# A change to a kernel

A Trainium2 kernel in raw Bass. Each change is traced through the code before it is run; then its result is given, and at the end why.

## The inputs

From the reference program:

~~~python
D_MODEL = 1024
BATCH = 1
SEQ = 1024
DEPTH = 1
DEC_BATCH = 1
DEC_SEQ = 32
PAST_LEN = 2048
CHUNK = 64
N_META = 16
Q_BLOCK = 128
EPS = 1e-6
NEG = -1e30
MLA_HEADS = 8
QK_NOPE = 64
QK_ROPE = 32
V_DIM = 64
Q_LORA = 256
KV_LORA = 128
ROPE_BASE = 10000.0
ATTN_SCALE = (QK_NOPE + QK_ROPE) ** -0.5
MLA_DIM = MLA_HEADS * V_DIM
MLA_COLS = Q_LORA + KV_LORA + QK_ROPE
RWKV_HEADS = 8
RWKV_HEAD = 64
RWKV_DIM = RWKV_HEADS * RWKV_HEAD
DECAY_LORA = 64
AAA_LORA = 64
GATE_LORA = 128
LNX_EPS = 64e-5
RWKV_COLS = 3 * RWKV_DIM + DECAY_LORA + AAA_LORA + GATE_LORA
IN_COLS = MLA_COLS + RWKV_COLS
MIX_DIM = MLA_DIM + RWKV_DIM
D_FF = -(-8 * D_MODEL // (3 * 256)) * 256
kernel_name = 'hymba_mla_rwkv7_streaming_step'
~~~

The reference program's inputs, by name, type and shape:

~~~text
x_prompt: float32 [1, 1024, 1024]
x_sample: float32 [1, 32, 1024]
cache_kv_latent: float32 [1, 2048, 128]
cache_k_rope: float32 [1, 2048, 32]
state_wkv: float32 [1, 8, 64, 64]
state_shift: float32 [1, 1792]
meta_tokens: float32 [16, 1024]
norm_mix_g: float32 [1024]
w_in: float32 [1024, 2208]
q_norm_g: float32 [256]
w_q_up: float32 [256, 768]
kv_norm_g: float32 [128]
w_kv_up: float32 [128, 1024]
qn_nope_g: float32 [64]
qn_rope_g: float32 [32]
kn_nope_g: float32 [64]
kn_rope_g: float32 [32]
attn_out_g: float32 [512]
mu_shift: float32 [1792]
w0: float32 [512]
w2: float32 [64, 512]
a0: float32 [512]
a2: float32 [64, 512]
g2: float32 [128, 512]
k_k: float32 [512]
k_a: float32 [512]
r_k: float32 [8, 64]
lnx_g: float32 [512]
lnx_b: float32 [512]
w_out: float32 [1024, 1024]
norm_ffn_g: float32 [1024]
w_gate: float32 [1024, 2816]
w_up: float32 [1024, 2816]
w_down: float32 [2816, 1024]
~~~

## The kernel

This version passes the check below. Parts that the changes do not touch are left out, as marked.

~~~python
import numpy as np
from contextlib import ExitStack
import concourse.bass as bass
from concourse import mybir
F32 = mybir.dt.float32
ALU = mybir.AluOpType
ACT = mybir.ActivationFunctionType
AX = mybir.AxisListType
P = 128
D = 1024
KD = D // P
SEQ, META, SAMPLE, PAST = 1024, 16, 32, 2048
CHUNK = 64
TILES = SEQ // P + 1
SAMPLE_ROW = CHUNK
H = 8
NOPE, ROPE, VD = 64, 32, 64
QKD = NOPE + ROPE
QL, KVL = 256, 128
MLA = QL + KVL + ROPE
RW = 512
# ... lines 22 to 28 left out
TOK = SEQ + SAMPLE
# ... lines 30 to 35 left out
DECAY = float(np.exp(np.float64(-0.5)))
ATTN_SCALE = float(QKD) ** -0.5
NEG = -1e30
LEVELS = (2, 4, 8, 16, 32)
VEC = {}
_at = 0
for _n, _w in (("q_norm_g", QL), ("kv_norm_g", KVL), ("kn_rope_g", ROPE), ("qn_nope_g", NOPE), ("qn_rope_g", ROPE),
               ("kn_nope_g", NOPE), ("mu_shift", RCOLS), ("w0", RW), ("a0", RW), ("k_k", RW), ("k_a", RW),
               ("r_k", RW), ("lnx_g", RW), ("lnx_b", RW)):
    VEC[_n] = (_at, _w)
    _at += _w
VECS = _at
CON = {}
_at = 0
for _n, _w in (("ident", P), ("one", 1), ("cum_inc", P), ("cum_exc", P), ("chunk", 2), ("b_mask", 2 * CHUNK),
               ("k_mask", 2 * CHUNK), ("eye", CHUNK), ("first", CHUNK), ("own", 2), ("levels", len(LEVELS) * CHUNK), ("live", 1),
               ("inv3", 3), ("inv24", 24), ("minus_half", 24), ("rope", TILES * 4 * ROPE // 2)):
# ... lines 53 to 55 left out
def constants():
    c = np.zeros((P, CONS), np.float32)
    def put(name, value):
        a, w = CON[name]
        c[:, a:a + w] = np.asarray(value, np.float32).reshape(P, w)
    row = np.arange(P)
    same = row[:, None] // CHUNK == row[None, :] // CHUNK
    put("ident", np.eye(P))
    put("one", np.ones((P, 1)))
    put("cum_inc", np.where(same & (row[:, None] <= row[None, :]), -DECAY, 0.0))
    put("cum_exc", np.where(same & (row[:, None] < row[None, :]), -DECAY, 0.0))
    put("chunk", np.where(row[:, None] // CHUNK == np.arange(2)[None, :], -DECAY, 0.0))
    i, t = (row % CHUNK)[:, None], np.arange(CHUNK)[None, :]
    pair = (i % 2 == 0) & (t == i + 1)
    put("b_mask", np.concatenate([pair, i <= t], 1))
    put("k_mask", np.concatenate([i < t, i <= t], 1))
    put("eye", i == t)
    put("own", row[:, None] // CHUNK == np.arange(2)[None, :])
    put("first", (i % 2 == 1) & (t == i - 1))
    put("levels", np.concatenate([(i // s % 2 == 1) & (t // s == i // s - 1) for s in LEVELS], 1))
    put("live", (row < META) | ((row >= SAMPLE_ROW) & (row < SAMPLE_ROW + SAMPLE)))
    put("inv3", np.broadcast_to([1 / QL, 1 / KVL, 1 / ROPE], (P, 3)))
    put("inv24", np.broadcast_to([1 / NOPE] * 16 + [1 / ROPE] * 8, (P, 24)))
    put("minus_half", np.full((P, 24), -0.5))
    half = ROPE // 2
    inv = np.float32(10000.0) ** (-np.arange(half, dtype=np.float32) / np.float32(half))
    pos = np.zeros((TILES, P), np.float32)
    pos[0, :META] = np.arange(META)
    pos[0, SAMPLE_ROW:SAMPLE_ROW + SAMPLE] = PAST + np.arange(SAMPLE)
    pos[1:] = (META + np.arange(SEQ)).reshape(TILES - 1, P)
    ang = pos.T[:, :, None] * inv[None, None, :]
    cos, sin = np.cos(ang), np.sin(ang)
    put("rope", np.concatenate([cos, cos, sin, -sin], 2).reshape(P, -1))
    return c
def bcast(ap, axis, n):
    shape = list(ap.shape)
    shape.insert(axis, n)
    return ap.unsqueeze(axis).broadcast_to(shape)
def layer_inputs(nc, g, io, phase):
# ... lines 95 to 103 left out
    wq = sb("wq", [P, QL // P, H * QKD])
    wkv = sb("wkv", [P, H * (NOPE + VD)])
    k_new = sb("k_new", [QKD, H, SAMPLE])
    q_new = sb("q_new", [QKD, H, SAMPLE])
    vec = sb("vec", [P, VECS])
# ... lines 109 to 116 left out
    krn = sb("krn", [P, 3, ROPE])
    kr = sb("kr", [P, ROPE])
# ... lines 119 to 123 left out
    g_cols = sb("g_cols", [P, 2])
    g_q = sb("g_q", [P, 1])
    tab_q = sb("tab_q", [P, 2, ROPE])
# ... lines 127 to 134 left out
    qts = area[0:QKD, 1536:2560].rearrange("p (h n) -> p h n", h=H)
    kts = area[0:QKD, 2816:3840].rearrange("p (h n) -> p h n", h=H)
# ... lines 137 to 169 left out
    SS_ = sb("state_s", [P, 4, CHUNK])
    both = psum[:, 512:1536].rearrange("p (a x) -> p a x", a=2)
# ... lines 172 to 174 left out
    CT, HQ, LAST = PAST // P, H * SAMPLE, TILES - 1
    def split(ap, *widths):
        at = [sum(widths[:i]) for i in range(len(widths) + 1)]
        return [ap[:, at[i]:at[i + 1]] for i in range(len(widths))]
    flat = lambda t: t[:, :, :].rearrange("p k n -> p (k n)")
    cT, krc, qa, r8 = split(flat(wsl[0]), CT * P, CT * ROPE, HQ, CT * 8)
    wT, krT, sqa, sqb, qr, ones = split(flat(wsl[1]), H * P, CT // 4 * P, RW, RW, HQ, P)
# ... lines 182 to 184 left out
    cT, krc, r8, wT = (x.rearrange("p (t n) -> p t n", n=n) for x, n in ((cT, P), (krc, ROPE), (r8, 8), (wT, P)))
    krT, cn = krT.rearrange("p (t n) -> p t n", n=P), cn.rearrange("p (t n) -> p t n", n=KVL + 1)
    sqs = [sqa, sqb]
    diag, pcs = (x.rearrange("p (f n) -> p f n", f=2) for x in (diag, pcs))
    sc = area[:, 0:CT * HQ].rearrange("p (t n) -> p t n", n=HQ)
    TOP, SPREAD, MIXED, TURNED, HEADS, OUT = range(1, 7)
    banks_a, banks_b, bank_c = [pb[0], pb[4]], [pb[6], pb[7]], pb[5]
    groups = [(a, min(a + 4, CT + 1)) for a in range(0, CT + 1, 4)]
    def score(a, b):
        return sc[:, a:b, :] if a < CT else sc_new.unsqueeze(1)
    def v_(name):
        a, w = VEC[name]
        return vec[:, a:a + w]
    def c_(name, rows=slice(0, P)):
        a, w = CON[name]
        return con[rows, a:a + w]
    v_rows = io.v.rearrange("t p h d -> (t p) h d")
    ident = c_("ident")
    heads = lambda ap: ap.rearrange("p (h n) -> p h n", h=H)
    eye8 = bcast(c_("eye"), 1, H)
    half = ROPE // 2
    n_lv = len(LEVELS)
    names = """x_in0 x_in1 con_in s_loaded x_squared xs_ok x_scaled ssq_ps mean_ok rstd_ok ip_ps p_ok sh_in
        lat_ssq st3_ms st3_ok lat_ok kr_ok latT_ps latT_ok xl_ok xk_ok xr_ok xv_ok lw_ok sg_e sg_ok loraT_ps loraT_ok lora_ps
        z_ok az_ok z_e a_e sig_ok a_ok up_ps sqk_ok sqq_ok v_ok kr96_ok gate_ok st24_ms st24_ok k96_ok q96_ok kT_ps qT_ps kts_ok qts_ok
        kkr_ok kksq_ok n8_ms n8_ok kk_ok kka_ok keff_ok rk_ok bon_ok cum_ps rR_e kK_e eA_ok kA_ok pc_ok R_ok A_ok B_ok K_ok
        XT_ps XT_act XT_dve G1_ps G2_ps Lraw_ok E_ok D_ok GBm_ok GKm_ok Ls_ok T1_ps T1_ok ED_ps GKV_ps GKV_ok AT_ps AT_ok W_ps W_ok
        SA_ps SA_ok dS_ps S_ok Y_ps bonv_ok yc_ok ysq_ok v8_ms v8_ok gate_ps rw_ok rwT_ps rwT_ok
        st_lat st_kv st_rw st_end init_ok w_sl0 w_sl1 w_sl2 dve_run act_run pool_run dve_once act_once pool_once
        cache_in cnew_in wT_ps wT_ok qn_ps qa_ok qr_ok krT_ps krT_ok kn_ps sq_ok red_ok ms_ok r_ok s_ps
        s1_ok sc_ok ct_ps ct_ok new_ok fill mx_ok end_ps top_ok diag_ok sub_ok e_ok inv_ok pcn_ok pct_ok
        asq_ok am_ok ar_ok as_ok at_ok""".split()
    s = {n: sem(n) for n in names}
    def tab(t):
        a = CON["rope"][0] + t * 2 * ROPE
        return con[:, a:a + 2 * ROPE]
    class Run:
        def __init__(self, engine, name):
            self.e, self.sem, self.n = engine, s[name], 0
        def __call__(self, ins):
            self.n += 1
            ins.then_inc(self.sem, 1)
            self.e.wait_ge(self.sem, self.n)
    def shifted(t):
        return 112 + 48 * t
    block = phase.block()
    @block.sync
    def _(sp):
        sp.dma_start(xt[0][:, :, :], io.x_tiles[0]).then_inc(s["x_in0"], 16)
        sp.dma_start(gmix[:, :], io.g_mix).then_inc(s["con_in"], 16)
        sp.dma_start(con[:, :], io.con).then_inc(s["con_in"], 16)
        for n in range(SLOTS):
            sp.dma_start(wsl[n][:, :, :], io.w_in[n]).then_inc(s[f"w_sl{n}"], 16)
# ... lines 238 to 245 stand in the diff
        def shift(f):
            b = f % 2
            pr, sh = proj[b][:, MLA:], mixed[b]
            sp.wait_ge(s["p_ok"], f * IPC + IPC)
            if f == 0:
                sp.wait_ge(s["init_ok"], 1)
                sp.dma_start(proj[b][P - 1:P, MLA:], proj[b][META - 1:META, MLA:]).then_inc(s["sh_in"], 16)
                for a in (0, CHUNK):
                    sp.dma_start(sh[a + 16:a + CHUNK, :], pr[a + 15:a + CHUNK - 1, :]).then_inc(s["sh_in"], 16)
                    sp.dma_start(sh[a + 1:a + 16, :], pr[a:a + 15, :]).then_inc(s["sh_in"], 16)
                sp.dma_start(sh[CHUNK:CHUNK + 1, :], io.state_shift).then_inc(s["sh_in"], 16)
                sp.dma_start(io.shift_s, pr[SAMPLE_ROW + SAMPLE - 1:SAMPLE_ROW + SAMPLE, :]).then_inc(s["sh_in"], 16)
                return
            if f >= 2:
                sp.wait_ge(s["Y_ps"], f - 1)
                sp.wait_ge(s["bonv_ok"], f - 1)
            sp.wait_ge(s["sh_in"], shifted(f - 1))
            sp.dma_start(sh[16:, :], pr[15:P - 1, :]).then_inc(s["sh_in"], 16)
            sp.dma_start(sh[1:16, :], pr[0:15, :]).then_inc(s["sh_in"], 16)
            sp.dma_start(sh[0:1, :], proj[1 - b][P - 1:P, MLA:]).then_inc(s["sh_in"], 16)
        def sample_loads():
            sp.dma_start(krc, io.cache_kr.rearrange("a n d -> n a d")).then_inc(s["cache_in"], 16)
            for i in range(4):
                sp.dma_start(cT[:, 4 * i:4 * i + 4, :], io.cache_c[4 * i:4 * i + 4].rearrange("a c n -> c a n")
                             ).then_inc(s["cache_in"], 16)
            sp.dma_start(g_at, io.g_attn).then_inc(s["cache_in"], 16)
            sp.wait_ge(s["fill"], 3)
            sp.wait_ge(s["st_lat"], 64)
            sp.dma_start(cn[0:SAMPLE, CT, 0:KVL], io.c_s).then_inc(s["cnew_in"], 16)
        def step(t):
            f = t + 1
            if f < TILES:
                shift(f)
                if f == LAST:
                    sample_loads()
                if f + 2 < TILES:
                    sp.wait_ge(s["ip_ps"], f * IPC + IPC)
                    sp.dma_start(xt[f % 2][:, :, :], io.x_tiles[f + 2]).then_inc(s[f"x_in{f % 2}"], 16)
            if t >= 1:
                store_rw(t - 1)
            if f < TILES:
                sp.wait_ge(s["kr_ok"], f + 1)
                if f == 0:
                    sp.dma_start(io.c_p[0:META, :], lat[0:META, QL:]).then_inc(s["st_lat"], 16)
                    sp.dma_start(io.kr_p[0:META, :], kr[0:META, :]).then_inc(s["st_lat"], 16)
                    sp.dma_start(io.c_s, lat[SAMPLE_ROW:SAMPLE_ROW + SAMPLE, QL:]).then_inc(s["st_lat"], 16)
                    sp.dma_start(io.kr_s, kr[SAMPLE_ROW:SAMPLE_ROW + SAMPLE, :]).then_inc(s["st_lat"], 16)
                else:
                    a = f * P + META - P
                    sp.dma_start(io.c_p[a:a + P, :], lat[:, QL:]).then_inc(s["st_lat"], 16)
                    sp.dma_start(io.kr_p[a:a + P, :], kr[:, :]).then_inc(s["st_lat"], 16)
# ... lines 297 to 312 left out
        for out, S in ((io.wkv_s, SS_), (io.wkv_p, SP_)):
# ... lines 314 to 322 left out
    def _(pe):
# ... lines 324 to 408 left out
        def transposes_k(f):
# ... lines 410 to 414 left out
            for h in range(H):
                last = pe.transpose(pb[4 + h // 4][0:QKD, h % 4 * P:(h % 4 + 1) * P], k96[:, h, :], ident)
            last.then_inc(s["kT_ps"], 1)
        def transposes_q(f):
# ... lines 419 to 421 left out
            for h in range(H):
                last = pe.transpose(pb[6 + h // 4][0:QKD, h % 4 * P:(h % 4 + 1) * P], q96[:, h, :], ident)
# ... lines 424 to 434 left out
        def transposes_x(f):
# ... lines 436 to 438 left out
            for kind, (buf, ok) in enumerate(((aA[f % 2], "A_ok"), (rR, "R_ok"), (aB[f % 2], "B_ok"), (kK[f % 2], "K_ok"))):
# ... lines 440 to 517 left out
        def state_in(t, c):
            S = SS_ if t == 0 and c == 1 else SP_
# ... lines 520 to 525 left out
            else:
                pe.wait_ge(s["init_ok"], 1)
# ... lines 528 to 535 left out
        def state_close(t, c):
            S = SS_ if t == 0 and c == 1 else SP_
# ... lines 538 to 562 left out
        def sample_setup(t, i):
# ... lines 564 to 580 left out
            else:
                pe.wait_ge(s["krT_ok"], 1)
                for h in range(H):
                    w = slice(h * SAMPLE, (h + 1) * SAMPLE)
                    mm(pb[0][:, w], wT[0:NOPE, h, :], q_new[0:NOPE, h, :])
# ... lines 586 to 589 left out
        def sample_keys(t, k):
# ... lines 591 to 600 left out
                pe.wait_ge(s["sq_ok"], k - 1)
            mm(A[:, :], cT[:, k, :], wkv[:, :].rearrange("p (h n) -> p h n", h=H)[:, :, 0:NOPE]).then_inc(s["kn_ps"], 1)
            if k < 2:
                pe.wait_ge(s["D_ok"], LAST * n_lv + 1)
            else:
                pe.wait_ge(s["sc_ok"], k - 1)
            mm(B[:, 0:HQ], cT[:, k, :], qa)
            r = slice(32 * (k % 4), 32 * (k % 4) + 32)
            mm(B[:, HQ:], krT[r, k // 4, :], qr[r, :]).then_inc(s["s_ps"], 1)
            if k % 4 == 3:
                i = k // 4
                if i:
                    pe.wait_ge(s["ct_ok"], i)
                else:
                    pe.wait_ge(s["rwT_ok"], LAST)
                for x in range(4):
                    last = pe.transpose(bank_c[:, x * P:(x + 1) * P], cT[:, 4 * i + x, :], ident)
                last.then_inc(s["ct_ps"], 1)
        def sample_top():
            pe.wait_ge(s["ct_ok"], CT // 4)
            pe.wait_ge(s["mx_ok"], CT + 1)
            for f in range(2):
                last = pe.transpose(bank_c[:, f * P:(f + 1) * P], mx[:, f * P:(f + 1) * P], ident)
            last.then_inc(s["end_ps"], 1)
            pe.wait_ge(s["diag_ok"], 2)
            for f in range(2):
                last = mm(banks_b[0][:, f * P:(f + 1) * P], ones, diag[:, f, :])
            last.then_inc(s["end_ps"], 1)
        def sample_mix():
            pe.wait_ge(s["sq_ok"], CT)
            pe.wait_ge(s["cnew_in"], 16)
            for i, (a, b) in enumerate(groups):
                pe.wait_ge(s["e_ok"], i + 1)
                for k in range(a, b):
                    for f in range(2):
                        last = mm(banks_a[f][:, 0:KVL + 1], score(k, k + 1)[:, 0, f * P:(f + 1) * P], cn[:, k, :], k == 0, k == CT)
            last.then_inc(s["end_ps"], 1)
        def sample_heads():
            pe.wait_ge(s["pcn_ok"], 2)
            for f in range(2):
                last = pe.transpose(bank_c[:, f * P:(f + 1) * P], pcs[:, f, :], ident)
            last.then_inc(s["end_ps"], 1)
            pe.wait_ge(s["pct_ok"], 1)
            for h in range(H):
                last = mm(banks_b[0][0:SAMPLE, h * VD:(h + 1) * VD], pcT[:, h * SAMPLE:(h + 1) * SAMPLE],
                          wkv[:, h * P + NOPE:(h + 1) * P])
            last.then_inc(s["end_ps"], 1)
            pe.wait_ge(s["as_ok"], 1)
            for j in range(4):
                last = pe.transpose(banks_b[1][:, j * SAMPLE:(j + 1) * SAMPLE], at_s[:, j * P:(j + 1) * P], ident[0:SAMPLE, 0:SAMPLE])
            last.then_inc(s["end_ps"], 1)
        pe.wait_ge(s["con_in"], 32)
# ... lines 653 to 659 stand in the diff
        transposes_lat(0)
        F(4)
        transposes_lora(0)
        F(2)
        lora(0)
        F(2)
        up(0)
        F(4)
        F(2)
        transposes_k(0)
        F(2)
        transposes_q(0)
        ssq(2, F)
        F(2)
        cum(0)
        F(2)
        transposes_x(0)
        F(2)
        scores_b(0)
        F.rest()
        scores_k(0)
        for t in range(TILES):
            f = t + 1
            F = Fill(t + 2)
            level_t(t, 0)
            F(2)
            sample_setup(t, 0)
            sample_keys(t, 0)
            level_ed(t, 0)
            sample_keys(t, 1)
            F(2)
            transposes_lat(f)
            level_t(t, 1)
            if t:
                transposes_rw(t - 1)
            F(2)
            sample_setup(t, 1)
            sample_keys(t, 2)
            level_ed(t, 1)
            F(1)
            transposes_lora(f)
            sample_keys(t, 3)
            level_t(t, 2)
            lora(f)
            F(1)
            sample_keys(t, 4)
            level_ed(t, 2)
            up(f)
            sample_setup(t, 2)
            sample_keys(t, 5)
            level_t(t, 3)
            F(2)
# ... lines 712 to 755 left out
    def _(act):
# ... lines 757 to 774 left out
        def squares_lat(f):
# ... lines 776 to 783 left out
            act.activation(junk[:, 0:ROPE], pr[:, QL + KVL:MLA], ACT.Square, accum_out=st3[:, 2:3]).then_inc(s["lat_ssq"], 1)
# ... lines 785 to 795 left out
            if f >= TILES:
                return
            xm = mixed[f % 2]
            act.wait_ge(s["xl_ok"], f + 1)
            run(act.activation(lw[:, 0:LORA], xm[:, 3 * RW:3 * RW + LORA], ACT.Tanh))
            copy(lw[:, LORA:P], xm[:, 3 * RW + LORA:3 * RW + P]).then_inc(s["lw_ok"], 1)
            act.activation(sg, xm[:, 3 * RW + P:], ACT.Tanh, scale=0.5).then_inc(s["sg_e"], 1)
        def lora_out(f):
            if f >= TILES:
                return
            act.wait_ge(s["loraT_ps"], f + 1)
            copy(loraT[f % 2][:, :], pb[6][:, 0:2 * P]).then_inc(s["loraT_ok"], 1)
        def sigmoids(f):
            if f >= TILES:
                return
            act.wait_ge(s["z_ok"], f + 1)
            act.activation(sig[:, :], sig[:, :], ACT.Tanh, scale=0.5).then_inc(s["z_e"], 1)
            act.wait_ge(s["az_ok"], f + 1)
            act.activation(av[:, :], av[:, :], ACT.Tanh, scale=0.5).then_inc(s["a_e"], 1)
        def key_squares(f):
            if f >= TILES:
                return
            act.wait_ge(s["kkr_ok"], f + 1)
            act.activation(tmp[:, :], kk[:, :], ACT.Square).then_inc(s["kksq_ok"], 1)
        def growth(f):
            if f >= TILES:
                return
            act.wait_ge(s["sig_ok"], f + 1)
            act.activation(aA[f % 2][:, :], sig[:, :], ACT.Exp, scale=DECAY).then_inc(s["eA_ok"], 1)
        def up_out(f):
            if f >= TILES:
                return
            act.wait_ge(s["up_ps"], f + 1)
            kv = [four(pb[4 + i][:, :]) for i in range(2)]
            qp = [four(pb[6 + i][:, 0:384]) for i in range(2)]
            run(act.activation(sqk[:, 0:4, :], kv[0][:, :, 0:NOPE], ACT.Square))
            act.activation(sqk[:, 4:8, :], kv[1][:, :, 0:NOPE], ACT.Square).then_inc(s["sqk_ok"], 1)
            run(act.activation(sqq[:, 0:4, :], qp[0], ACT.Square))
            act.activation(sqq[:, 4:8, :], qp[1], ACT.Square).then_inc(s["sqq_ok"], 1)
            run(copy(vst[:, 0:4, :], kv[0][:, :, NOPE:]))
            copy(vst[:, 4:8, :], kv[1][:, :, NOPE:]).then_inc(s["v_ok"], 1)
            act.wait_ge(s["kr_ok"], f + 1)
            copy(k96[:, :, NOPE:], bcast(kr[:, :], 1, H)).then_inc(s["kr96_ok"], 1)
        def keys_out(f):
            if f >= TILES:
                return
            act.wait_ge(s["kT_ps"], f + 1)
            run(copy(kts[:, 0:4, :], four(pb[4][0:QKD, :])))
            copy(kts[:, 4:8, :], four(pb[5][0:QKD, :])).then_inc(s["kts_ok"], 1)
        def queries_out(f):
            if f >= TILES:
                return
# ... lines 848 to 853 stand in the diff
                last.then_inc(s["act_once"], 1)
                act.wait_ge(s["act_once"], 1)
                copy(k_new[:, :, :], kts[:, :, SAMPLE_ROW:SAMPLE_ROW + SAMPLE]).then_inc(s["act_once"], 1)
                last = copy(q_new[:, :, :], qts[:, :, SAMPLE_ROW:SAMPLE_ROW + SAMPLE])
            last.then_inc(s["qts_ok"], 1)
        def decays(f):
            if f >= TILES:
                return
            act.wait_ge(s["cum_ps"], f + 1)
            act.activation(kK[f % 2][:, :], pb[4][:, :], ACT.Exp, scale=-1.0).then_inc(s["kK_e"], 1)
            act.activation(rR[:, :], pb[4][:, :], ACT.Exp).then_inc(s["rR_e"], 1)
            act.activation(pc[f % 2][:, :], pb[6][:, 0:8], ACT.Exp).then_inc(s["pc_ok"], 1)
        def x_out(f):
            if f >= TILES:
                return
            act.wait_ge(s["XT_ps"], f + 1)
            run(copy(XT[:, 0], pb[4][:, :].rearrange("p (a n) -> p a n", a=4)))
            copy(XT[:, 1], pb[5][:, :].rearrange("p (a n) -> p a n", a=4)).then_inc(s["XT_act"], 1)
        def l_out(f):
            if f >= TILES:
                return
            act.wait_ge(s["G1_ps"], f + 1)
            run(copy(Lraw[:, 0::2, :], four(pb[6][:, 0:256])))
            copy(Lraw[:, 1::2, :], four(pb[7][:, 0:256])).then_inc(s["Lraw_ok"], 1)
        def e_out(t, i):
            act.wait_ge(s["ED_ps"], t * n_lv + i + 1)
            copy(by_pair(Em), y_ps).then_inc(s["E_ok"], 1)
        def values_out(t):
            act.wait_ge(s["GKV_ps"], t + 1)
            act.wait_ge(s["ED_ps"], t * n_lv + n_lv)
            copy(GKV[:, :, :], heads(pb[3][:, :])).then_inc(s["GKV_ok"], 1)
        def absorbed(t):
            act.wait_ge(s["AT_ps"], t + 1)
            copy(AT, psum[:, 512:1536].rearrange("p (c x) -> p c x", c=2)[:, :, 0:256].rearrange("p c (j n) -> p c j n", j=4)).then_inc(s["AT_ok"], 1)
        def y_square(t):
            act.wait_ge(s["yc_ok"], t + 1)
            if t:
                act.wait_ge(s["rw_ok"], t)
            act.activation(ysq[:, :], yb[:, :], ACT.Square).then_inc(s["ysq_ok"], 1)
        def gate_out(t):
            act.wait_ge(s["gate_ps"], t + 1)
            act.wait_ge(s["v8_ms"], t + 1)
            copy(ysq[:, :], pb[3][:, :]).then_inc(s["gate_ok"], 1)
        def sample_setup(t, i):
            if t != LAST - 1:
                return
            if i < 2:
                act.wait_ge(s["wT_ps"], i + 1)
                copy(wT[:, 4 * i:4 * i + 4, :], four(pb[0][:, :])).then_inc(s["wT_ok"], 1)
            else:
                act.wait_ge(s["krT_ps"], 1)
                copy(krT, pb[0][:, :].rearrange("p (i n) -> p i n", i=CT // 4)).then_inc(s["krT_ok"], 1)
                for r in (slice(0, 32), slice(64, 96)):
                    copy(qr[r, :], q_new[NOPE:, :, :].rearrange("p h n -> p (h n)")).then_inc(s["qr_ok"], 1)
# ... lines 908 to 920 left out
        def sample_weights():
            for i, (a, b) in enumerate(groups):
# ... lines 923 to 1001 left out
    def _(pool):
        run = Run(pool, "pool_run")
        tt = pool.tensor_tensor
# ... lines 1005 to 1047 left out
        def keys(f):
            if f >= TILES:
                return
            pool.wait_ge(s["xk_ok"], f + 1)
            tt(kk[:, :], mixed[f % 2][:, k_cols], v_("k_k"), ALU.mult).then_inc(s["kkr_ok"], 1)
        def key_norms(f):
            if f >= TILES:
                return
            rsqrt(n8[:, :], n8[:, :], "n8_ok", "n8_ms", f, 8)
        def qk_norms(f):
            if f >= TILES:
                return
            rsqrt(st24[:, :], st24[:, :], "st24_ok", "st24_ms", f, 24)
        def lat_norms(f):
            if f >= TILES:
                return
            rsqrt(st3[:, :], st3[:, :], "st3_ok", "st3_ms", f, 3)
        def products(f):
            if f >= TILES:
                return
            xm = mixed[f % 2]
            pool.wait_ge(s["a_ok"], f + 1)
            pool.wait_ge(s["kk_ok"], f + 1)
            pool.wait_ge(s["keff_ok"], f + 1)
            tt(av[:, :], av[:, :], kk[:, :], ALU.mult).then_inc(s["kka_ok"], 1)
            pool.wait_ge(s["xr_ok"], f + 1)
            run(tt(tmp[:, :], xm[:, r_cols], v_("r_k"), ALU.mult))
            tt(tmp[:, :], tmp[:, :], keff[:, :], ALU.mult).then_inc(s["rk_ok"], 1)
        def receptance(f):
            if f >= TILES:
                return
            pool.wait_ge(s["A_ok"], f + 1)
            tt(rR[:, :], rR[:, :], mixed[f % 2][:, r_cols], ALU.mult).then_inc(s["R_ok"], 1)
        def bonus(t):
            pool.wait_ge(s["bon_ok"], t + 1)
            if t:
                pool.wait_ge(s["rw_ok"], t)
            run(tt(heads(bv[:, :]), heads(mixed[t % 2][:, v_cols]), bcast(b8[t % 2][:, :], 2, CHUNK), ALU.mult))
            tt(bv[:, :], bv[:, :], v_("lnx_b"), ALU.add).then_inc(s["bonv_ok"], 1)
        def sample_fill(t):
            if t != LAST - 1:
                return
            pool.wait_ge(s["ip_ps"], TILES * IPC)
            pool.memset(cn[:, CT, :], 0.0).then_inc(s["fill"], 1)
            pool.memset(ones, 1.0).then_inc(s["fill"], 1)
            pool.wait_ge(s["fill"], 2)
            pool.memset(cn[:, :, KVL:], 1.0).then_inc(s["fill"], 1)
        def sample_norms(t, first, n):
            if t != LAST:
                return
            for k in range(first, first + n):
                pool.wait_ge(s["ms_ok"], k + 1)
# ... lines 1100 to 1112 stand in the diff
        keys(0)
        key_norms(0)
        mixes_v(0)
        qk_norms(0)
        products(0)
        pool.wait_ge(s["p_ok"], IPC)
        square_x(2)
        row_factor(2)
        receptance(0)
        level_mask(0, 0)
        level_mask(0, 1)
        for t in range(TILES):
            f = t + 1
            sample_fill(t)
            lat_norms(f)
            level_mask(t, 2)
            sample_norms(t, 0, 2)
            mixes_r(f)
            level_mask(t, 3)
            sample_norms(t, 2, 2)
            keys(f)
            mixes_v(f)
            level_mask(t, 4)
            key_norms(f)
            qk_norms(f)
            products(f)
            square_x(t + 3)
            bonus(t)
            sample_norms(t, 4, 12)
            receptance(f)
            row_factor(t + 3)
            level_mask(f, 0)
            level_mask(f, 1)
            rsqrt(v8[:, :], v8[:, :], "v8_ok", "v8_ms", t, 8)
        pool.wait_ge(s["am_ok"], 1)
        tt(norm[0:SAMPLE, :], norm[0:SAMPLE, :], c_("minus_half")[0:SAMPLE, 0:1], ALU.pow).then_inc(s["ar_ok"], 1)
    @block.vector
    def _(dve):
        run = Run(dve, "dve_run")
        tt, ts, stt = dve.tensor_tensor, dve.tensor_scalar, dve.scalar_tensor_tensor
        red = lambda out, in_: dve.tensor_reduce(out, in_, AX.X, ALU.add)
        four = lambda bank: bank.rearrange("p (h n) -> p h n", h=4)
        def named(ins, name, value):
            ins.then_inc(s[name], 1)
            dve.wait_ge(s[name], value)
        def x_sum(p):
            if p >= TILES:
                return
            dve.wait_ge(s["x_squared"], p + 1)
            if p:
                dve.wait_ge(s["ssq_ps"], p)
            red(xs[:, :], xsq[:, :, :].rearrange("p k n -> p n k")).then_inc(s["xs_ok"], 1)
# ... lines 1165 to 1186 left out
        def rope_key(f):
# ... lines 1188 to 1192 left out
            run(tt(krn[:, 1, :], krn[:, 0, :], tb[:, 0:ROPE], ALU.mult))
            run(tt(krn[:, 2, :], krn[:, 0, :], tb[:, ROPE:], ALU.mult))
# ... lines 1195 to 1226 left out
        def rates(f):
# ... lines 1228 to 1231 left out
            if f == 0:
                last.then_inc(s["dve_once"], 1)
                dve.wait_ge(s["dve_once"], 2)
# ... lines 1235 to 1238 left out
        def qk_sums(f):
# ... lines 1240 to 1244 left out
            run(red(st24[:, 8:16], sqq[:, :, 0:NOPE]))
            run(red(st24[:, 16:24], sqq[:, :, NOPE:]))
# ... lines 1247 to 1258 left out
        def keys(f):
# ... lines 1260 to 1264 left out
            run(tt(k96[:, 0:4, 0:NOPE], kv[0][:, :, 0:NOPE], bcast(st24[:, 0:4], 2, NOPE), ALU.mult))
            named(tt(k96[:, 4:8, 0:NOPE], kv[1][:, :, 0:NOPE], bcast(st24[:, 4:8], 2, NOPE), ALU.mult), "k96_ok", f + 1)
        def queries(f):
# ... lines 1268 to 1270 left out
            for i in range(2):
                run(tt(q96[:, 4 * i:4 * i + 4, 0:NOPE], qp[i][:, :, 0:NOPE], bcast(st24[:, 8 + 4 * i:12 + 4 * i], 2, NOPE), ALU.mult))
                run(tt(q96[:, 4 * i:4 * i + 4, NOPE:], qp[i][:, :, NOPE:], bcast(st24[:, 16 + 4 * i:20 + 4 * i], 2, ROPE), ALU.mult))
            rot = q96[:, :, NOPE:]
# ... lines 1275 to 1284 left out
        def decayed_bk(f):
# ... lines 1286 to 1289 left out
            if f == 0:
                ts(kK[b][:, :], kK[b][:, :], c_("live"), None, ALU.mult).then_inc(s["dve_once"], 1)
                dve.wait_ge(s["dve_once"], 3)
# ... lines 1293 to 1341 left out
        def state_out(t, c):
            S = SS_ if t == 0 and c == 1 else SP_
# ... lines 1344 to 1368 left out
        def sample_setup(t):
            if t != LAST - 1:
                return
            dve.wait_ge(s["ip_ps"], TILES * IPC)
            for r in (slice(32, 64), slice(96, 128)):
                dve.tensor_copy(qr[r, :], q_new[NOPE:, :, :].rearrange("p h n -> p (h n)")).then_inc(s["qr_ok"], 1)
            named(dve.memset(sc_new, NEG), "new_ok", 1)
            dve.wait_ge(s["qn_ps"], 1)
            dve.tensor_copy(qa, pb[0][:, 0:HQ]).then_inc(s["qa_ok"], 1)
            named(dve.tensor_copy(sc_new[0:SAMPLE, :], pb[0][0:SAMPLE, HQ:]), "new_ok", 2)
            named(dve.tensor_copy(mx, sc_new), "mx_ok", 1)
        def sample_scores(t, k):
            if t != LAST:
                return
            if k < CT:
                if k == 0:
                    dve.wait_ge(s["st_kv"], kv_stored(TILES))
                dve.wait_ge(s["sq_ok"], k + 1)
                named(red(r8[:, k, :], heads(sqs[k % 2])), "red_ok", k + 1)
                ts(r8[:, k, :], r8[:, k, :], 1.0 / NOPE, EPS, ALU.mult, ALU.add).then_inc(s["ms_ok"], 1)
            if k:
                k, B = k - 1, banks_b[(k - 1) % 2]
                dve.wait_ge(s["s_ps"], k + 1)
                dve.wait_ge(s["r_ok"], k + 1)
                named(tt(heads(sc[:, k, :]), heads(B[:, 0:HQ]), bcast(r8[:, k, :], 2, SAMPLE), ALU.mult), "s1_ok", k + 1)
                named(tt(sc[:, k, :], sc[:, k, :], B[:, HQ:], ALU.add), "sc_ok", k + 1)
                named(tt(mx, mx, sc[:, k, :], ALU.max), "mx_ok", k + 2)
        def sample_top():
            dve.wait_ge(s["end_ps"], TOP)
            named(dve.tensor_reduce(top, bank_c[:, 0:2 * P].rearrange("p (f n) -> p f n", f=2), AX.X, ALU.max), "top_ok", 1)
            for f in range(2):
                ts(diag[:, f, :], ident, top[:, f:f + 1], None, ALU.mult).then_inc(s["diag_ok"], 1)
        def sample_weights():
            dve.wait_ge(s["end_ps"], SPREAD)
            for a, b in groups:
                tt(score(a, b), score(a, b), bcast(banks_b[0][:, 0:HQ], 1, b - a), ALU.subtract).then_inc(s["sub_ok"], 1)
        def sample_heads():
            dve.wait_ge(s["end_ps"], MIXED)
            for f in range(2):
                dve.reciprocal(inv[:, f:f + 1], banks_a[f][:, KVL:KVL + 1]).then_inc(s["inv_ok"], 1)
            dve.wait_ge(s["inv_ok"], 2)
            for f in range(2):
                ts(pcs[:, f, :], banks_a[f][:, 0:KVL], inv[:, f:f + 1], None, ALU.mult).then_inc(s["pcn_ok"], 1)
            dve.wait_ge(s["end_ps"], TURNED)
            dve.tensor_copy(pcT, bank_c[:, 0:HQ]).then_inc(s["pct_ok"], 1)
            dve.wait_ge(s["asq_ok"], 1)
            ts(norm[0:SAMPLE, :], norm[0:SAMPLE, :], 1.0 / MLA_OUT, EPS, ALU.mult, ALU.add).then_inc(s["am_ok"], 1)
            dve.wait_ge(s["ar_ok"], 1)
            ts(at_s, banks_b[0][0:SAMPLE, :], norm[0:SAMPLE, 0:1], None, ALU.mult).then_inc(s["as_ok"], 1)
            dve.wait_ge(s["end_ps"], OUT)
            dve.wait_ge(s["cache_in"], 96)
            tt(g.mix_s[:, :, :], banks_b[1][:, 0:P].rearrange("p (j n) -> p j n", j=4), bcast(g_at, 2, SAMPLE), ALU.mult
               ).then_inc(s["at_ok"], 1)
# ... lines 1422 to 1429 stand in the diff
        lats(0)
        rope_key(0)
        mix_lora(0)
        mix_key(0)
        lora_add(0)
        key_norm(0)
        rates(0)
        qk_sums(0)
        key_mods(0)
        keys(0)
        queries(0)
        x_sum(2)
        row_mean(2)
        decayed_a(0)
        decayed_bk(0)
        bonus_sum(0)
        x_out(0)
        masks_b(0)
        masks_k(0)
        for t in range(TILES):
            f = t + 1
            level_t(t, 0)
            sample_scores(t, 0)
            lat_means(f)
            if t:
                y_out(t - 1)
            lats(f)
            level_d(t, 0)
            sample_scores(t, 1)
            rope_key(f)
            level_t(t, 1)
            sample_scores(t, 2)
            mix_lora(f)
            level_d(t, 1)
            sample_scores(t, 3)
            mix_key(f)
            level_t(t, 2)
            sample_scores(t, 4)
            lora_add(f)
            level_d(t, 2)
            sample_scores(t, 5)
            key_norm(f)
            rates(f)
            level_t(t, 3)
            sample_scores(t, 6)
            qk_sums(f)
            level_d(t, 3)
            sample_scores(t, 7)
            key_mods(f)
            level_t(t, 4)
            sample_scores(t, 8)
            keys(f)
# ... lines 1482 to 1510 left out
def prompt_attention(nc, g, io, phase):
# ... lines 1512 to 1518 left out
    at = [sum(SEQ - q for q in first[:k]) for k in range(TILES + 1)]
# ... lines 1520 to 1529 left out
    ones = sb("ones", [P, P])
    g_attn = sb("g_attn", [P, 4])
    ident = con[:, CON["ident"][0]:CON["ident"][0] + P]
    one = con[:, CON["one"][0]:CON["one"][0] + 1]
# ... lines 1534 to 1539 left out
    through = [max(u for u, (kt, _, _) in enumerate(units_b) if kt <= k) + 1 for k in range(TILES)]
# ... lines 1541 to 1571 left out
    def _(sp):
        def load_qk(head):
            b = head % 4
            sp.dma_start(qT[b][0:QKD, :], io.qT[:, head, :]).then_inc(s[f"qk_in{b}"], 16)
            sp.dma_start(kT[b][0:QKD, :], io.kT[:, head, :]).then_inc(s[f"qk_in{b}"], 16)
# ... lines 1577 to 1599 left out
    def _(pe):
        def maxima(head):
            b = head % 4
            pe.wait_ge(s[f"qk_in{b}"], head // 4 * 32 + 32)
            for u, (t, _, x, y, _) in enumerate(units_a):
# ... lines 1605 to 1609 left out
                pe.matmul(bank(pos)[:, 0:y - x], qT[b][0:QKD, t * P:(t + 1) * P], kT[b][0:QKD, x:y], start=True, stop=True
# ... lines 1611 to 1620 left out
        def weights(head):
            b = head % 4
            pe.wait_ge(s["r_ok"], head * NR + NR)
            for u, (k, x, y) in enumerate(units_b):
# ... lines 1625 to 1645 left out
        def sums(pair):
            pe.wait_ge(s["ones_ok"], 1)
            pe.wait_ge(s["tot_ok"], 2 * pair + 2)
            for half in range(2):
                pe.wait_ge(s["raw_ok"], 2 * pair + half + 1)
                for a in range(2):
                    last = pe.matmul(pb[6 + half][64 * a:64 * a + 64, :], ones[:, 0:64], tot[a][:, half * HALF:half * HALF + HALF],
# ... lines 1653 to 1676 left out
        for t in range(QT_N):
            pe.wait_ge(s["diag_ok"], t + 1)
            last = pe.matmul(pb[6 + t // 4][:, t % 4 * P:(t % 4 + 1) * P], ones[:, :], diag[:, t, :], start=True, stop=True)
# ... lines 1680 to 1682 left out
    def _(act):
        def rows(head):
            for u in range(NR):
                act.wait_ge(s["r_ps"], head * NR + u + 1)
                act.activation(qT[head % 4][QKD:QKD + 1, u * 512:(u + 1) * 512], bank(pos_r(head, u))[0:1, :], ACT.Copy
                               ).then_inc(s["r_ok"], 1)
        def weights(head):
            p = pT[head % 2]
            for u, (k, x, y) in enumerate(units_b):
# ... lines 1692 to 1694 left out
                if x == first[k]:
                    steps = [80] if k == 0 else [16, 80] if k < QT_N else [16]
                    parts = [(x + CHUNK * i, x + CHUNK * i + CHUNK, n) for i, n in enumerate(steps)]
# ... lines 1698 to 1729 left out
    def _(pool):
# ... lines 1731 to 1763 left out
        for b in range(4):
            fix(qT[b][QKD:P, :], 0.0)
            fix(kT[b][QKD:P, :], 0.0)
            fix(kT[b][QKD:QKD + 1, :], 1.0)
# ... lines 1768 to 1770 left out
        pool.memset(ones[:, :], 1.0).then_inc(s["ones_ok"], 1)
# ... lines 1772 to 1781 left out
    def _(dve):
        def maxima(head):
            for u, (t, slot, x, y, end) in enumerate(units_a):
# ... lines 1785 to 1822 left out
def tail(nc, g, io, phase):
# ... lines 1824 to 1840 left out
    ones = hid_[:, 6 * TOK:6 * TOK + P]
# ... lines 1842 to 1872 left out
    def _(sp):
# ... lines 1874 to 1896 left out
        for n, (nh, j) in enumerate(DOWN):
# ... lines 1898 to 1938 left out
    def _(pe):
# ... lines 1940 to 1949 left out
        def row_sums():
            pe.wait_ge(s["acc_ok"], KD)
            for t, w in enumerate(width):
                last = pe.matmul(pb[6][0:w, t:t + 1], acc[:, t * P:t * P + w], ones[:, 0:1], start=True, stop=True)
            last.then_inc(s["ssq_ps"], 1)
        def row_factors():
            pe.wait_ge(s["diag_ok"], TT_)
            for t, w in enumerate(width):
                last = pe.matmul(pb[4 + t // 4][:, t % 4 * P:t % 4 * P + w], ones[0:w, :], diag[0:w, t, 0:w], start=True, stop=True)
# ... lines 1959 to 2010 left out
        for n, (nh, j) in enumerate(DOWN):
# ... lines 2012 to 2085 left out
        tt = pool.tensor_tensor
# ... lines 2087 to 2120 left out
    def _(dve):
        tt, stt = dve.tensor_tensor, dve.scalar_tensor_tensor
# ... lines 2123 to 2126 left out
        dve.memset(ones, 1.0).then_inc(s["zero"], 1)
# ... lines 2128 to 2208 left out
        for n, (nh, j) in enumerate(DOWN):
# ... lines 2210 to 2258 left out
    def __exit__(self, *a):
        return self.ctx.__exit__(*a)
    def sb(self, name, shape):
        return self.ctx.enter_context(self.nc.sbuf_tensor(name, shape, F32))
    def block(self):
        return self.ctx.enter_context(self.nc.Block())
class Shared:
    pass
def nc_bank_run(g, first, n):
    return g.psum[:, 512 * first:512 * (first + n)]
def hybrid_layer(nc, io):
    with ExitStack() as ctx:
        g = Shared()
        taken = []
        def take(name):
            taken.append(nc.alloc_semaphore(name=name))
            return taken[-1]
        g.sem = take
        psum = ctx.enter_context(nc.psum_tensor("psum", [P, 8 * 512], F32))
        g.psum = psum
        g.pb = [psum[:, 512 * i:512 * (i + 1)] for i in range(8)]
        g.con = ctx.enter_context(nc.sbuf_tensor("con", [P, CONS], F32))
        with Phase(nc) as early:
            g.mix_s = early.sb("mix_s", [P, 4, SAMPLE])
            with Phase(nc) as phase:
                layer_inputs(nc, g, io, phase)
            nc.clear_and_free_semaphores(taken)
            nc.all_engine_barrier()
            g.mixT = early.sb("mixT", [P, KD, TOK])
            for part in (prompt_attention, tail):
                with Phase(nc) as phase:
                    part(nc, g, io, phase)
def kernel(**inputs):
    import concourse.bacc as _bacc
    from concourse.bass_utils import run_bass_kernel_spmd as _run
    a = {n: np.asarray(v) for n, v in inputs.items()}
    T = np.ascontiguousarray
    rows = np.zeros((TILES * P, D), np.float32)
    rows[0:META] = a["meta_tokens"]
    rows[SAMPLE_ROW:SAMPLE_ROW + SAMPLE] = a["x_sample"][0]
    rows[P:] = a["x_prompt"][0]
    pairs = np.zeros((P, 4, P), np.float32)
    for h in range(H):
        r = slice(CHUNK * (h % 2), CHUNK * (h % 2) + CHUNK)
        pairs[r, h // 2, r] = a["state_wkv"][0, h].T
    ext = {
        "x_tiles": T(rows.reshape(TILES, P, KD, P).transpose(0, 3, 2, 1)),
        "x_cols": T(np.concatenate([a["x_prompt"][0], a["x_sample"][0]]).T.reshape(KD, P, TOK)),
        "w_in": T(a["w_in"].reshape(KD, P, IPC, IPW).transpose(2, 1, 0, 3)),
        "g_mix": T(a["norm_mix_g"].reshape(KD, P).T),
        "con": constants(),
        "vec": np.concatenate([a[n].reshape(-1) for n in VEC]),
# ... lines 2311 to 2317 stand in the diff
        "cache_c": T(a["cache_kv_latent"][0].reshape(PAST // P, P, KVL).transpose(0, 2, 1)),
        "cache_kr": a["cache_k_rope"][0].reshape(PAST // P, P, ROPE),
        "g_attn": T(a["attn_out_g"].reshape(4, P).T),
        "g_ffn": T(a["norm_ffn_g"].reshape(KD, P).T),
        "w_out": T(a["w_out"].reshape(KD, P, KD, P).transpose(2, 1, 0, 3)),
        "w_gate": T(a["w_gate"].reshape(KD, P, FB, P).transpose(2, 1, 0, 3)),
        "w_up": T(a["w_up"].reshape(KD, P, FB, P).transpose(2, 1, 0, 3)),
        "w_down": T(a["w_down"].reshape(FB, P, KD, P).transpose(2, 1, 0, 3)),
    }
    outs = {
        "y": (KD, P, TOK), "c_p": (KEYS, KVL), "kr_p": (KEYS, ROPE), "wkv_p": (P, 4, CHUNK), "shift_p": (1, RCOLS),
        "c_s": (SAMPLE, KVL), "kr_s": (SAMPLE, ROPE), "wkv_s": (P, 4, CHUNK), "shift_s": (1, RCOLS),
    }
    scratch = {"kT": (H, QKD, KEYS), "qT": (H, QKD, SEQ), "v": (TILES, P, H, VD), "rwT": (4, P, TILES * P)}
    nc = _bacc.Bacc("TRN2", target_bir_lowering=False, num_devices=1)
    io = Shared()
    arrays = {}
    io.x_tiles = None
    handles = {}
    for n, v in ext.items():
        arrays["in_" + n] = v
        handles[n] = nc.dram_tensor("in_" + n, v.shape, F32, kind="ExternalInput").ap()
    for n, v in outs.items():
        handles[n] = nc.dram_tensor("out_" + n, v, F32, kind="ExternalOutput").ap()
    for n, v in scratch.items():
        handles[n] = nc.dram_tensor("scratch_" + n, v, F32, kind="Internal").ap()
    handles["kT"] = handles["kT"].rearrange("h d n -> d h n")
    handles["qT"] = handles["qT"].rearrange("h d n -> d h n")
    handles["rwT"] = handles["rwT"].rearrange("j p n -> p j n")
    vars(io).update(handles)
    hybrid_layer(nc, io)
    r = _run(nc, [arrays], core_ids=[0]).results[0]
    def state(x):
        return T(x.reshape(2, CHUNK, 4, CHUNK).transpose(2, 0, 3, 1).reshape(1, H, CHUNK, CHUNK))
    y = r["out_y"].reshape(D, TOK).T
    return (T(y[None, :SEQ]), T(y[None, SEQ:]), r["out_c_p"][None], r["out_kr_p"][None], state(r["out_wkv_p"]),
            r["out_shift_p"], r["out_c_s"][None], r["out_kr_s"][None], state(r["out_wkv_s"]), r["out_shift_s"])
~~~

## The check

Each version is built for the chip and then run in the instruction-level simulator with its race detector on. The run must end, and the outputs must be finite and agree with the reference within bounds. A version can fail by a data race, a semaphore race, a deadlock, NaN or inf, wrong values, a read of memory that it has not written, or a refusal by the build. The simulator fills memory that was never written with NaN and refuses most reads of bytes that still belong to an earlier tile.

## Change 1, to the kernel above

~~~diff
--- before.py
+++ after.py
@@ -238,8 +238,11 @@
         sp.dma_start(xt[1][:, :, :], io.x_tiles[1]).then_inc(s["x_in1"], 16)
         for dst, src in ((vec[:, :], io.vec.partition_broadcast(P)), (w2a2[:, :], io.w2a2), (wq[:, :, :], io.w_q_up),
                          (wkv[:, :], io.w_kv_up), (g2[:, :], io.g2), (SS_[0:64], io.state_wkv[0:64, :, 0:64]),
-                         (SS_[64:], io.state_wkv[64:, :, 64:]), (g_cols[0:QKD, :], io.g_cols)):
+                         (SS_[64:], io.state_wkv[64:, :, 64:])):
             sp.dma_start(dst, src).then_inc(s["s_loaded"], 16)
+        for i, name in enumerate(("qn_nope_g", "kn_nope_g")):
+            a = VEC[name][0]
+            sp.dma_start(g_cols[0:NOPE, i:i + 1], io.vec[a:a + NOPE].rearrange("(d o) -> d o", o=1)).then_inc(s["s_loaded"], 16)
         def store_rw(t):
             sp.wait_ge(s["rwT_ok"], t + 1)
             sp.dma_start(io.rwT[:, :, t * P:(t + 1) * P], rwT[:, :, :]).then_inc(s["st_rw"], 16)
@@ -653,7 +656,7 @@
         F = Fill(0)
         ssq(0, F)
         F.rest()
-        pe.wait_ge(s["s_loaded"], 16 * 8)
+        pe.wait_ge(s["s_loaded"], 16 * 9)
         F = Fill(1)
         pe.wait_ge(s["p_ok"], IPC)
         ssq(1, F)
@@ -848,6 +851,7 @@
             act.wait_ge(s["qT_ps"], f + 1)
             if f == 0:
                 act.wait_ge(s["dve_once"], 1)
+                act.wait_ge(s["init_ok"], 1)
             run(copy(qts[:, 0:4, :], four(pb[6][0:QKD, :]), scale=g_q[0:QKD, 0:1]))
             last = copy(qts[:, 4:8, :], four(pb[7][0:QKD, :]), scale=g_q[0:QKD, 0:1])
             if f == 0:
@@ -1100,13 +1104,14 @@
                 tt(r8[:, k, :], r8[:, k, :], c_("minus_half")[:, 0:8], ALU.pow).then_inc(s["r_ok"], 1)
         pool.memset(SP_[:, :, :], 0.0).then_inc(s["pool_once"], 1)
         pool.memset(mixed[0][0:1, :], 0.0).then_inc(s["pool_once"], 1)
-        pool.wait_ge(s["pool_once"], 2)
+        pool.memset(g_q[NOPE:QKD, :], 1.0).then_inc(s["pool_once"], 1)
+        pool.wait_ge(s["pool_once"], 3)
         pool.sem_inc(s["init_ok"], 1)
         pool.wait_ge(s["con_in"], 32)
         square_x(0)
         row_factor(0)
         square_x(1)
-        pool.wait_ge(s["s_loaded"], 16 * 8)
+        pool.wait_ge(s["s_loaded"], 16 * 9)
         row_factor(1)
         lat_norms(0)
         mixes_r(0)
@@ -1422,8 +1427,8 @@
         x_sum(0)
         row_mean(0)
         x_sum(1)
-        dve.wait_ge(s["s_loaded"], 16 * 8)
-        tt(g_q[0:QKD, :], g_cols[0:QKD, 0:1], g_cols[0:QKD, 1:2], ALU.mult).then_inc(s["dve_once"], 1)
+        dve.wait_ge(s["s_loaded"], 16 * 9)
+        tt(g_q[0:NOPE, :], g_cols[0:NOPE, 0:1], g_cols[0:NOPE, 1:2], ALU.mult).then_inc(s["dve_once"], 1)
         dve.wait_ge(s["dve_once"], 1)
         row_mean(1)
         lat_means(0)
@@ -2311,7 +2316,6 @@
         "w_q_up": T(a["w_q_up"].reshape(QL // P, P, H * QKD).transpose(1, 0, 2)),
         "w_kv_up": a["w_kv_up"],
         "w2a2": np.concatenate([a["w2"], a["a2"]]),
-        "g_cols": T(np.stack([np.concatenate([a[n].reshape(-1), np.ones(ROPE, np.float32)]) for n in ("qn_nope_g", "kn_nope_g")], axis=1)),
         "g2": a["g2"],
         "state_wkv": pairs,
         "state_shift": a["state_shift"],
~~~

### Trace

1. The diff, hunk by hunk.
- SP loads: the `g_cols[0:QKD, :]` load from `io.g_cols` leaves the tuple. Two new DMAs write `g_cols[0:64, 0:1]` and `g_cols[0:64, 1:2]` from slices of `io.vec`, each adding 16 to `s_loaded`.
- PE: the `s_loaded` wait goes from 128 to 144.
- ACT `queries_out(0)`: a new wait `init_ok >= 1` before the copies that read `g_q[0:QKD, 0:1]`.
- Pool: a new `memset(g_q[64:96, :], 1.0)` adds 1 to `pool_once`, whose wait goes from 2 to 3. The `s_loaded` wait goes to 144.
- DVE: the `s_loaded` wait goes to 144, and the product into `g_q` shrinks from partitions 0:96 to 0:64.
- Host: the input `g_cols` is dropped.

2. The count on `s_loaded`. Do the increments reach the new target exactly? Before the change the tuple held vec, w2a2, wq, wkv, g2, `SS_[0:64]`, `SS_[64:]` and g_cols: eight DMAs, 128, the `16 * 8` of the passing code. That agreement leaves no room for a further unordered increment elsewhere. After the change the tuple holds seven DMAs, 112. Trip i = 0 brings the total to 128 and trip i = 1 to 144. PE, pool and DVE all wait for `16 * 9` = 144. The Trainium skill, "DMA: Bandwidth & Descriptors", states that completion is not in issue order and that only the full count means all data landed. A wait at 144 is the full count of all nine transfers, so one set of increments meets it. A remaining wait at 128 would be ambiguous. No such wait stands in the printed lines, and ACT's opening lines (923 to 1001) are left out.

3. The source slices. `VEC` runs q_norm_g at 0 (256 wide), kv_norm_g at 256 (128), kn_rope_g at 384 (32), qn_nope_g at 416 (64), qn_rope_g at 480 (32), kn_nope_g at 512 (64). Trip 0 reads `io.vec[416:480]` into column 0, trip 1 reads `io.vec[512:576]` into column 1. `"vec": np.concatenate([a[n].reshape(-1) for n in VEC])` lays the one-dimensional input out in that same order. The removed host line stacked qn_nope_g in column 0 and kn_nope_g in column 1, so rows 0 to 63 receive the same numbers as before.

4. The shape of the new DMAs. Is the transfer legal for the SP queue? The source `(d o) -> d o` with o = 1 is [64, 1] float32. The destination is [64, 1] float32, partitions 0 to 63 through dim 0, element offset 0 or 1 in a row of two. There is no cast, accumulate or transpose, so HWDGE can carry it. The last dim has size 1 on both sides, so no stepped run exists in it. Each partition gets one 4-byte descriptor: 64 over 16 engines, four each, far under the 65,535 limit. Byte offsets 0 and 4 are multiples of the element size.

5. The two DMAs against each other. They are in flight together and both land in partitions 0 to 63 of `g_cols`. Is that a write-write race? Trip 0 names bytes 0 to 3 of each row and trip 1 names bytes 4 to 7. No element is named twice, so nothing needs ordering. The DMA page does list read-modify-write for transfers under 512 B. Whether that can disturb a neighbouring word, the Trainium skill does not say. The removed load wrote 8-byte rows, also under that size, though as one transfer. By access pattern the two are disjoint, and that is what the step rests on.

6. Reads of `g_cols`. Partitions 64 to 95 are no longer written. Does anything read them? The DVE line now reads `g_cols[0:NOPE, 0:1]` and `g_cols[0:NOPE, 1:2]`, exactly the written elements, after `dve.wait_ge(s["s_loaded"], 16 * 9)`. Both inputs start at partition 0, in one quadrant. It is the only read of `g_cols` in the printed code. The old ones in rows 64 to 95 served to give 1 · 1 in `g_q`.

7. Writes of `g_q`. The readers take `scale=g_q[0:QKD, 0:1]`, partitions 0 to 95. DVE writes 0 to 63 and increments `dve_once` to 1. Pool writes 64 to 95 with 1.0, the old product. The two ranges are disjoint and together cover 0 to 95, so DVE and pool need no order between them. The memset targets SBUF, which GpSimd may write. It starts at partition 64, a quadrant start, and spans 32 partitions. Its neighbours on pool write `SP_` and `mixed[0][0:1, :]`, other tensors, and read nothing.

8. The order from the memset to the ACT read. Pool increments `pool_once` on each of three memsets, then runs `pool.wait_ge(s["pool_once"], 3)`, then `pool.sem_inc(s["init_ok"], 1)`. The `sem_inc` alone would not signal completion. The wait before it passes only after all three engine-attached increments, which fire at completion. The old code had two increments and a wait at 2, and the new one has three and a wait at 3, again the full count. ACT at f = 0 waits `dve_once >= 1` for rows 0 to 63 and `init_ok >= 1` for rows 64 to 95, and then issues both copies. For f = 1, 4 and 8 the waits are skipped. ACT has already passed them in its own stream, and no printed line writes `g_q` again.

9. The new wait on `init_ok`. Can it be ambiguous or block? One printed increment exists, value 1. SP in `shift(0)` and PE in `state_in` wait for the same value, and `wait_ge` consumes nothing. The increment comes at the start of pool's stream, before `pool.wait_ge(s["con_in"], 32)`, and depends only on pool's own memsets. No cycle through ACT can form. `pool_once` has no other printed user.

10. Progress on 144. SP issues the nine loads in its opening lines with no wait printed between them. The waits on PE, pool and DVE therefore depend on nothing these engines produce. `dve_once` keeps its single first increment, so the later waits at 2 and 3 see the same counts.

11. The host side. `io.g_cols` no longer exists as a handle. Its one printed use was the removed tuple entry. `io.vec` is still declared and is read by three DMAs, reads only. SBUF allocations are unchanged: `g_cols` stays [128, 2] and `g_q` [128, 1].

12. Weighing. No fault follows from the printed lines. The counts 144 and 3 are full counts, the values in `g_q` equal the old ones, and every element read is written first. The riskiest new access is ACT's read of `g_q[64:96]`, written by pool. It is closed by `act.wait_ge(s["init_ok"], 1)` behind `pool.wait_ge(s["pool_once"], 3)`. The residual risks are the builder's handling of the single-element column DMAs and a wait in lines left out. The forecast is that the version passes.

Verdict before the run: it passes the check (chance of passing: 85 in 100).

### Result

The version failed with a data race.

~~~text
RaceCondition: Serialization hazard (Pool instruction with Q7 core 4 writing SBUF partitions 64-79 then Pool instruction with Q7 core 0 writing SBUF partitions 64-79): the earlier instruction is Pool instruction #5 and engine Pool is only synchronized with Pool instructions through #4 when the current instruction issues; two Q7 cores both reading, or both writing, the same 16 SBUF partitions at the same time can corrupt data and hang the Pool engine (seen on trn2 hardware). Make the Pool engine wait for the earlier instruction's completion before it issues the current one.
Earlier instruction:
I-6902 :  PL Memset out=[dt.float32@state_p_set:[[256, 128], [1, 256]]] mode=Const constant=0  update:S[pool_once]++1
Current instruction:
I-6904 :  PL Memset out=[dt.float32@g_q_set+64:[[1, 32], [1, 1]]] mode=Const constant=1065353216  update:S[pool_once]++1
~~~

## Trying a fix

The message names two Pool memsets: the earlier is #5, on `state_p_set` with 256 elements per partition over 128 partitions, the current one is on `g_q_set+64` with 32 partitions. The first is the memset of `SP_`, where core 4 has partitions 64-79. Cores are counted from the operand's start partition, so in `pool.memset(g_q[NOPE:QKD, :], 1.0)`, the line that set the fault off, core 0 has 64-79. Pool is synchronized only through #4, because the only wait on `pool_once` stands after all three memsets. Separate tensors do not help: the partitions coincide. One repair is to make Pool see #5 complete before it issues the `g_q` memset. A wait for 2 directly before that memset does so.

~~~diff
--- before.py
+++ after.py
@@ -1105,4 +1105,5 @@
         pool.memset(SP_[:, :, :], 0.0).then_inc(s["pool_once"], 1)
         pool.memset(mixed[0][0:1, :], 0.0).then_inc(s["pool_once"], 1)
+        pool.wait_ge(s["pool_once"], 2)
         pool.memset(g_q[NOPE:QKD, :], 1.0).then_inc(s["pool_once"], 1)
         pool.wait_ge(s["pool_once"], 3)
~~~

The count reaches 2 only when the memsets of `SP_` and `mixed[0][0:1, :]` have both completed, so core 4 is done before core 0 writes 64-79. The third increment follows that wait, and the wait for 3 still covers the later Pool work and `init_ok`. No deadlock arises, since both increments come earlier in the same stream. What remains is a fault that the early stop hid, such as a left-out `s_loaded` wait or the new column loads. Chance of passing: 90 in 100.

The patched version passed the check.

The run confirms the patch in the simulator; the patched version was not run on a chip. It cures the fault: both earlier memsets complete before the third is issued. It gives up their overlap with it. The part of the wait that covers `pool.memset(mixed[0][0:1, :], 0.0)` is slightly more order than this fault needs. A wait for 1 placed directly after the `SP_` memset is another place to mend it.

## Why change 1 failed

The deciding rule comes from the message: two Q7 cores must not both read, or both write, the same 16 partitions at once, even in different tensors. The Trainium skill, "GPSIMD Engine Reference", agrees that consecutive Pool instructions do not order the cores.

Before the change, both unwaited memsets started at partition 0, so core 0 served partition 0 in each. The message reports corruption and hangs seen on trn2.

On a chip. This kernel is not run.

The trace in hindsight. Step 7 went wrong: "Its neighbours on pool write `SP_` and `mixed[0][0:1, :]`, other tensors, and read nothing." It took disjoint bytes as enough and never asked which core serves which partitions. The printed code showed three memsets back to back with no wait, the first from partition 0 and the third from partition 64. The warning in the Trainium skill, "GPSIMD Engine Reference", that cores run into the next Pool instruction independently called for that question.

Step 2 places ACT's opening lines at 923 to 1001, but ACT's block opens just before the left-out lines 757 to 774. Step 12 is false where it says "No fault follows from the printed lines": the hazard follows from the printed memsets and their start partitions. It also ranked ACT's read of `g_q[64:96]` as riskiest; the patched version leaves it untouched and passes. The counts 128, 144 and 3 and the offsets 416 and 512 recount correctly.

To carry over. When a Pool instruction is added whose operand starts at a partition other than 0, check the unwaited Pool instructions before and after it for access of the same kind (both reading, or both writing) to the same 16-partition groups, in any tensor, and look for a completion wait or an explicit drain between them.
